# A change to a kernel

A Trainium2 kernel in raw Bass. Each change is traced through the code before it is run; then its result is given, and at the end why.

## The inputs

From the reference program:

~~~python
D_MODEL = 2048
BATCH = 1
SEQ = 256
DEPTH = 1
NSA_HEADS = 16
NSA_KV_GROUPS = 4
NSA_HEAD_DIM = 128
CMP_BLOCK = 32
CMP_STRIDE = 16
SEL_BLOCK = 64
SEL_TOPK = 16
WINDOW = 512
Q_BLOCK = 128
ROPE_THETA = 10000.0
FORCED_SCORE = 1.0e4
SSM_EXPAND = 2
SSM_D_INNER = SSM_EXPAND * D_MODEL
SSM_HEAD_DIM = 64
SSM_HEADS = SSM_D_INNER // SSM_HEAD_DIM
SSM_GROUPS = 8
SSM_STATE = 128
CONV_WIDTH = 4
SSD_CHUNK = 128
XBC_W = SSM_D_INNER + 2 * SSM_GROUPS * SSM_STATE
D_FF = 4 * D_MODEL
EPS = 1e-6
NEG_INF = -1e30
TINY = 1e-30
Q_W = NSA_HEADS * NSA_HEAD_DIM
KV_W = NSA_KV_GROUPS * NSA_HEAD_DIM
NSA_GATE_W = 3 * NSA_HEADS
IN_SIZES = (Q_W, KV_W, KV_W, KV_W, KV_W, KV_W, KV_W, NSA_GATE_W,
            SSM_D_INNER, XBC_W, SSM_HEADS, 2 * D_MODEL)
IN_W = sum(IN_SIZES)
kernel_name = "nsa_mamba2_gated_hybrid_block"
~~~

The reference program's inputs, by name, type and shape:

~~~text
x: float32 [1, 256, 2048]
positions: int32 [1, 256]
norm_mix_w: float32 [1, 2048]
w_in: float32 [1, 2048, 19568]
cmp_pos_k: float32 [1, 32, 128]
cmp_pos_v: float32 [1, 32, 128]
cmp_k_w1: float32 [1, 4096, 128]
cmp_k_w2: float32 [1, 128, 128]
cmp_v_w1: float32 [1, 4096, 128]
cmp_v_w2: float32 [1, 128, 128]
conv_w: float32 [1, 4, 6144]
conv_b: float32 [1, 6144]
dt_bias: float32 [1, 64]
a_log: float32 [1, 64]
ssm_d: float32 [1, 64]
ssm_norm_w: float32 [1, 4096]
w_proj_nsa: float32 [1, 2048, 2048]
w_proj_ssm: float32 [1, 4096, 2048]
w_out: float32 [1, 2048, 2048]
norm_mlp_w: float32 [1, 2048]
w_up: float32 [1, 2048, 8192]
w_down: float32 [1, 8192, 2048]
norm_final_w: float32 [2048]
~~~

## The kernel

This version passes the check below. Parts that the changes do not touch are left out, as marked.

~~~python
from contextlib import ExitStack
import numpy as np
import concourse.bass as bass
from concourse import mybir
F32 = mybir.dt.float32
F32R = mybir.dt.float32r
BF16 = mybir.dt.bfloat16
I32 = mybir.dt.int32
ALU = mybir.AluOpType
ACT = mybir.ActivationFunctionType
AX = mybir.AxisListType
ds = bass.ds
P = 128
S = 256
# ... lines 15 to 17 left out
NG = 4
# ... lines 19 to 26 left out
SH = 64
DI = 4096
XBCW = DI + 2 * SG * P
NC = 512
KT = 16
# ... lines 32 to 40 left out
CN1, CSN, CN2, CCB, CCW, CPK, CPV = 0, 16, 48, 64, 112, 304, 336
C_SMALL, C_KC, C_VC, C_KS, C_VS, C_KW, C_VW, C_AT = 0, 1, 2, 3, 4, 5, 6, 7
# ... lines 43 to 45 left out
C_PB1 = C_L1 + 8
# ... lines 47 to 51 left out
E_U, E_KC, E_VC, E_KS, E_KW, E_AT = 0, 4, 5, 6, 7, 8
# ... lines 53 to 68 left out
def build(nc, a, out):
    ctx = ExitStack()
    with ctx:
        def sb(name, shape, dt=F32, c=ctx):
            return c.enter_context(nc.sbuf_tensor(name, shape, dt))
        def sem(name):
            return ctx.enter_context(nc.semaphore(name))
        acc = [[ctx.enter_context(nc.psum_tensor(f"acc{i}{t}", [P, NC], F32)) for t in range(2)] for i in range(2)]
        TR = [ctx.enter_context(nc.psum_tensor(f"tr{b}", [P, NC], F32)) for b in range(2)]
        X6 = ctx.enter_context(nc.psum_tensor("x6", [P, NC], F32))
        X7 = ctx.enter_context(nc.psum_tensor("x7", [P, NC], F32))
# ... lines 80 to 82 left out
        LAh = sb("LAh", [P, KT, S], F32R)
        LAl = sb("LAl", [P, KT, S], F32R)
        LBh = sb("LBh", [P, KT, S], F32R)
        LBl = sb("LBl", [P, KT, S], F32R)
        GA = sb("GA", [P, 2, D])
        GB = sb("GB", [P, 2, D])
        BCT = sb("BCT", [P, KT, S])
        H = BCT[:, :, :].rearrange("p a b -> p (a b)").rearrange("p (t n) -> p t n", t=2)
        XR = sb("XR", [P, 2, NC])
        Y = sb("Y", [P, 2, NC])
# ... lines 93 to 99 stand in the diff
        DST = sb("DST", [P, SH])
        EA1 = sb("EA1", [P, SH])
        DBC = sb("DBC", [P, SH])
        CWs = sb("CWs", [P, 5, 4])
        SS = sb("SS", [P, 16])
        SS2 = sb("SS2", [P, 2, 4])
        VV = sb("VV", [P, 4])
        RSX = sb("RSX", [P, 4])
# ... lines 108 to 113 stand in the diff
        s_mm = sem("group_multiplied")
        s_acc = sem("chunk_evacuated")
        s_xa = sem("act_half_evacuated")
# ... lines 117 to 128 left out
        s_ss = sem("squares_summed")
# ... lines 130 to 136 left out
        s_dts = sem("dt_steps_dve")
        s_dta = sem("dt_steps_act")
        s_acs = sem("cumulative_sums")
# ... lines 140 to 154 left out
        s_xs = sem("conv_output_ready")
        s_pg = sem("scan_operands_staged")
        s_xd = sem("scan_inputs_ready")
# ... lines 158 to 165 stand in the diff
        s_stc = sem("state_copied")
        s_y0 = sem("first_chunk_product")
        s_y0d = sem("first_chunk_read")
        s_ey = sem("second_chunk_products")
# ... lines 170 to 172 left out
        s_e3 = sem("y_transposed")
        s_e3a = sem("y_read_by_act")
        s_e3d = sem("y_read_by_dve")
# ... lines 176 to 183 left out
        def load_chunk(sp, C, w, k0, c0, n=NC, extra=None):
# ... lines 185 to 191 left out
        def split_hi(act, C, j):
# ... lines 193 to 200 left out
            act.activation(hi[:, sl, :, 0:n], raw[:, sl, :, 0:n], ACT.Copy).then_inc(s_hi, 1)
        def split_lo(dve, C, j):
# ... lines 203 to 205 left out
            dve.tensor_tensor(lo[:, sl, :, 0:n], raw[:, sl, :, 0:n], hi[:, sl, :, 0:n].bitcast(F32),
                              ALU.subtract).then_inc(s_lo, 1)
        def slots(eng, split, C, n, hooks, last=False):
            for s in range(n):
                g = s + LEAD
                if not (last and g >= n):
                    split(eng, C + g // 8, g % 8)
                for h in hooks.get(s, ()):
                    h()
        def mm_chunk(pe, C, par, Lh, Ll, hooks, s0=0, need=None, n=NC):
            if not (isinstance(C, int) and C < 2):
                pe.wait_ge(s_acc, C - 1)
            for j in range(8):
                for (se, v) in (need or {}).get(j, ()):
                    pe.wait_ge(se, v)
                mm_group(pe, 8 * C + j, par, j, Lh, Ll, n)
                for h in hooks.get(s0 + j, ()):
                    h()
# ... lines 224 to 242 left out
        def pe_turn(pe, e, src, ready=(), banks=None, sm=None):
            if banks is None:
                pe_event(pe, e, ready)
            else:
                for (se, v) in ready:
                    pe.wait_ge(se, v)
            for b in range(2):
                for ct in (2 * b, 2 * b + 1):
                    for t in range(2):
                        x = pe.transpose((banks or TR)[b][:, (ct % 2) * S + t * P:(ct % 2) * S + (t + 1) * P],
                                         src[:, t, ct * P:(ct + 1) * P], identf[:, :])
                x.then_inc(sm or s_tr, 1)
        def act_split_t(act, e, Lh, k0, wc=None, banks=None, sm=None, done=None):
            for b in range(2):
                act.wait_ge(sm or s_tr, 2 * e + b + 1)
                for c in range(2):
                    ct = 2 * b + c
                    o = Lh[:, k0 + ct, :] if isinstance(k0, int) else Lh[:, ds(k0 + ct, 1), :]
                    src = (banks or TR)[b][:, c * S:(c + 1) * S]
                    if not isinstance(k0, int):
                        src = src.unsqueeze(1)
                    x = act.activation(o, src, ACT.Copy, scale=wc[:, ct:ct + 1] if wc is not None else 1.0)
                x.then_inc(done or s_tra, 1)
        def dve_split_t(dve, e, Lh, Ll, k0, wc=None, banks=None, sa=None, done=None):
            for b in range(2):
                dve.wait_ge(sa or s_tra, 2 * e + b + 1)
                for c in range(2):
                    ct = 2 * b + c
                    dyn = not isinstance(k0, int)
                    o = Ll[:, ds(k0 + ct, 1), :] if dyn else Ll[:, k0 + ct, :]
                    h = Lh[:, ds(k0 + ct, 1), :] if dyn else Lh[:, k0 + ct, :]
                    src = (banks or TR)[b][:, c * S:(c + 1) * S]
                    if dyn:
                        src = src.unsqueeze(1)
                    if wc is None:
                        x = dve.tensor_tensor(o, src, h.bitcast(F32), ALU.subtract)
                    else:
                        x = dve.scalar_tensor_tensor(o, src, wc[:, ct:ct + 1], h.bitcast(F32), ALU.mult, ALU.subtract)
            x.then_inc(done or s_trd, 1)
        XCT = sb("XCT", [P, 8, S])
        XC = XCT[:, 0:4, :]
# ... lines 284 to 296 left out
        KV = view(NG * S, "p (g s) -> p g s", g=NG)
# ... lines 298 to 300 left out
        W2 = view(2 * HD, "p (n d) -> p n d", n=2)
        ROWS = view(3 * SH, "p (n h) -> p n h", n=3)
        SM = view(2 * SMALL, "p (t n) -> p t n", t=2)
# ... lines 304 to 309 stand in the diff
            return GB[:, t, D - NC + b * S:D - NC + (b + r1 - r0) * S]
        def V_(t, b):
            return V3[:, 2 * t + b, :] if t + b < 2 else GA[:, 1, D - NC:D]
        VCB = GA[0:NCMP, 0, D - NC:D].rearrange("p (g d) -> p g d", g=NG)
        flat_y = Y[:, :, :].rearrange("p t n -> p (t n)")
# ... lines 315 to 336 left out
        def key_cols(b, g):
            return KG[:, g:g + 2, :, b * P:(b + 1) * P]
        post = ExitStack()
# ... lines 340 to 352 stand in the diff
        CBB = flat_th[:, 0:3 * P].rearrange("p (n l) -> p n l", n=3)
# ... lines 354 to 359 stand in the diff
            last = {12: 11, 13: 11}
            return {last.get(s, s): h for s, h in hooks.items()}
        def heads4(x):
            return x.rearrange("p (h d) -> p h d", h=4)
# ... lines 364 to 367 left out
        SMT = Y[0:SMALL, 1, 0:S]
# ... lines 369 to 420 left out
        def _(pool):
            def rms(n, width, o):
                pool.wait_ge(s_ss, n)
# ... lines 424 to 448 left out
            small = [
# ... lines 450 to 459 left out
                (DBC[:, :], a["ssm_d"].partition_broadcast(P)),
# ... lines 461 to 469 left out
            for n, w in enumerate(("cmp_k_w1", "cmp_v_w1")):
                for q in range(4):
                    pool.wait_ge(s_lo, 8 * n + 2 * q + 6)
                    i0, i1 = CMP // 4 * q, CMP // 4 * (q + 1)
                    pool.dma_start(w1v[n][:, :, :].rearrange("p t n -> p (t n)").rearrange("p (i h) -> p i h", i=CMP)[:, i0:i1, :],
# ... lines 475 to 480 stand in the diff
                pool.tensor_copy(CWs[:, 0:4, :], taps[:, :, ds(tile, 4)]).then_inc(s_cw, 1)
                pool.tensor_copy(CWs[:, 4, :], COLS[:, ds(tile + CCB, 4)]).then_inc(s_cw, 1)
            pool.wait_ge(s_kcr, 2)
            pool.wait_ge(s_vcd, 1)
            pool.wait_ge(s_acc, C_AT)
            with pool.Fori(0, NG) as i:
# ... lines 487 to 490 left out
                for kt in range(2):
                    for b in range(2):
                        pool.tensor_copy(VSs[:, kt, b, :], V_(kt, b)[:, ds(HD * i, HD)]).then_inc(s_stage, 1)
                pool.tensor_copy(VCs[0:NCMP, :].unsqueeze(1), VCB[:, ds(i, 1), :]).then_inc(s_stage, 1)
# ... lines 495 to 513 stand in the diff
                    pool.tensor_tensor(heads8(XD[:, t, :]), heads8(XTOK[:, t, :]),
                                       DBC[:, ds(8 * g, 8)].unsqueeze(2).broadcast_to([P, 8, SH]),
# ... lines 516 to 542 stand in the diff
            pool.dma_start(GA[:, 0, :], a["norm_final_w"].partition_broadcast(P)).then_inc(s_wf, 16)
            for n, o in ((1, RS[:, 2:4]), (2, RS[:, 0:2])):
                pool.wait_ge(s_v, n)
                pool.tensor_tensor(o, VV[:, 0:2], mhalf[:, 0:2], ALU.pow).then_inc(s_pow, 1)
        @block.tensor
        def _(pe):
            pe.wait_ge(s_const, 1)
            pe.wait_ge(s_nw, 16)
            pe.transpose(X6[:, 0:16], NAT[0:16, 4, :], identf[0:16, 0:16]).then_inc(s_colp, 1)
            for n in range(4):
                free = [(s_tra, 2 * n - 2), (s_trd, n - 1)] if n > 1 else []
                pe_turn(pe, E_U + n, GA[:, :, NC * n:NC * (n + 1)], [(s_x[n], 16)] + free, banks=UB[n % 2], sm=s_tr)
# ... lines 555 to 577 left out
            def cumsum():
                pe.wait_ge(s_dts, 2)
                da = DA[:, :, :].rearrange("p t h -> p (t h)")
                pe.wait_ge(s_colc, 2)
                pe.matmul(X6[:, 0:P], tri[:, :], da, start=True, stop=True)
                pe.matmul(X6[:, P:2 * P], ones[:, :], da, start=True, stop=True).then_inc(s_acs, 1)
# ... lines 584 to 591 left out
            def compress_k2():
                pe.wait_ge(s_hs, 1)
                pe.wait_ge(s_w2, 32)
                pe.wait_ge(s_dts, 3)
                pe.matmul(X6[0:NG * NCMP, 0:HD], HS[:, :], W2[:, 0, :], start=True, stop=True).then_inc(s_hid, 1)
            def compress_k3():
                pe.wait_ge(s_kcr, 1)
                n = NG * NCMP
                pe.transpose(X6[:, P:P + n], KCN[:, 0, :], identf[0:n, 0:n]).then_inc(s_hid, 1)
            def compress_v2():
                pe.wait_ge(s_hs, 2)
                pe.wait_ge(s_kcr, 2)
                for g in range(NG):
                    x = pe.matmul(X6[0:NCMP, HD * g:HD * (g + 1)], HS[:, NCMP * g:NCMP * (g + 1)], W2[:, 1, :],
# ... lines 606 to 612 stand in the diff
                                             4: [compress_k3], 6: [lambda: compress(1)]})
            mm_chunk(pe, C_VS, 0, LAh, LAl, {0: [compress_v2],
                                             2: [lambda: pe_turn(pe, E_KS, Y, [(s_rope, 1)])]})
            mm_chunk(pe, C_KW, 1, LAh, LAl, {})
            mm_chunk(pe, C_VW, 0, LAh, LAl, {2: [lambda: pe_turn(pe, E_KW, Y, [(s_rope, 2)])]})
            def scores(i, r, e):
# ... lines 619 to 624 left out
                for b in range(2):
                    pe.matmul(X6[:, b * S + P:b * S + S], identb[:, :], maskq[:, :], start=(b == 0), stop=False,
# ... lines 627 to 637 left out
            def turn_probs(i, r, e):
                pe_event(pe, e, [(s_p, 4 * i + r + 1)])
                for b in range(2):
# ... lines 641 to 643 left out
                    pe.transpose(TR[b][:, 384:512], PC[:, b, :], identf[:, :]).then_inc(s_tr, 1)
# ... lines 645 to 654 left out
            for i in range(0, NG):
                C, e = C_AT + 4 * i, E_AT + PER_AT * i
                hooks = {SL_Q: [lambda: pe_turn(pe, e + EQ, Y, [(s_rope, i + 3)])],
                         SL_BC: [lambda: pe_turn(pe, e + EBC, XR, [(s_acc, C + 2)])]}
# ... lines 659 to 664 left out
                for k in range(4):
                    mm_chunk(pe, C + k, (C_AT + k) % 2, LAh, LAl,
                             {s - 8 * k: v for s, v in hooks.items() if s // 8 == k})
            for i in range(0, 2):
# ... lines 669 to 711 stand in the diff
                    for ct in range(4):
                        x = pe.transpose(TR[t][:, ct * P:(ct + 1) * P], XC[:, ct, t * P:(t + 1) * P], identf[:, :])
                    x.then_inc(s_tr, 1)
            def scan_iteration(C, par, e, m, g=None):
                hooks = scan_hooks(g) if g is not None else {}
                hooks[8] = hooks.get(8, []) + [lambda: pe_turn(pe, e, XR, [(s_acc, C + 1)])]
                hooks[15] = [lambda: turn_back(e + 1, m)]
                for k in range(2):
                    mm_chunk(pe, C + k, (par + k) % 2, LAh, LAl, {s - 8 * k: v for s, v in hooks.items() if s // 8 == k})
# ... lines 721 to 723 left out
            for i in range(0, 2):
                for k in range(2):
                    mm_chunk(pe, C_PB1 + 2 * i + k, (C_PB1 + k) % 2, LBh, LBl, {}, need={0: [(s_e3d, 5)]})
# ... lines 727 to 730 left out
            pe.wait_ge(s_acc, C_PB2 - 1)
            for s, (c, j) in enumerate(PAIR):
                if s == 6:
                    pe.wait_ge(s_acc, C_PB2)
                if s == 12:
                    pe.wait_ge(s_e3d, 9)
# ... lines 737 to 756 left out
        def _(act):
# ... lines 758 to 760 left out
            def copy_t(e, o):
                act.wait_ge(s_tr, 2 * e + 1)
                act.activation(o, TR[0][:, :].rearrange("p (a s) -> p a s", a=2) if len(o.shape) == 3 else
                               TR[0][:, :].rearrange("p (a k n) -> p a k n", a=2, k=2), ACT.Copy).then_inc(s_tra, 2)
# ... lines 765 to 771 left out
            def squares_of_x(t):
                for n in range(4):
                    act.wait_ge(s_x[n], 16)
                act.activation(XCT[:, :, :].rearrange("p a s -> p (a s)"), GA[:, t, :], ACT.Square,
                               accum_out=SS[:, t:t + 1])
                act.drain().then_inc(s_ss, 1)
# ... lines 778 to 782 left out
            def copy_small():
                act.wait_ge(s_mm, 8)
                act.activation(SMT[:, :], acc[0][0][0:SMALL, 0:S], ACT.Copy).then_inc(s_smt, 1)
            def gates_dt():
                act.wait_ge(s_rx, 1)
                act.wait_ge(s_smt, 2)
                act.activation(SM[:, 0, :], acc[0][1][:, 0:SMALL], ACT.Copy, scale=RSX[:, 0:1]).then_inc(s_xa, 1)
                act.wait_ge(s_acc, 1)
                act.activation(SM[:, :, 0:3 * NH], SM[:, :, 0:3 * NH], ACT.Tanh, scale=0.5).then_inc(s_dta, 1)
                act.wait_ge(s_small, 16 * N_SMALL)
                act.activation(ROWS[:, 1, :], ROWS[:, 1, :], ACT.Exp).then_inc(s_dta, 1)
            def softplus():
                act.wait_ge(s_dts, 1)
# ... lines 796 to 804 stand in the diff
            def hidden(n, cnt):
                act.wait_ge(s_hid, cnt)
# ... lines 807 to 813 stand in the diff
            slots(act, split_hi, C_VS, 8, {2: [lambda: copy_t(E_KS, key_cols(0, 0))],
                                           7: [lambda: take(C_VS, 0, V_(0, 0))]})
            slots(act, split_hi, C_KW, 8, {7: [lambda: take(C_KW, 1, XR[:, 0, :])]})
            slots(act, split_hi, C_VW, 8, {2: [lambda: copy_t(E_KW, key_cols(1, 0))],
                                           7: [lambda: take(C_VW, 0, V_(0, 1))]})
            def exps(n):
                act.wait_ge(s_nm, n + 1)
                for k in range(4):
                    b = k % 2
                    o = PB[:, S * b:S * (b + 1)] if k < 2 else PB[:, 512 + P * b:512 + P * (b + 1)]
                    src = X6[:, S * b:S * (b + 1)] if k < 2 else X7[:, P * b:P * (b + 1)]
                    act.activation(o, src, ACT.Exp, scale=SCALE, bias=NM[:, k:k + 1], accum_out=SUM[:, k:k + 1])
                act.activation(EC[:, :, :], SCB[:, :, :], ACT.Exp).then_inc(s_ex, 1)
            def copy_probs(e):
                act.wait_ge(s_tr, 2 * e + 1)
                act.activation(PTS[:, 0, :], TR[0][:, :], ACT.Copy).then_inc(s_tra, 2)
            def head_out(h, e):
                act.wait_ge(s_tr, 2 * e + 2)
                act.activation(LBh[:, ds(h, 1), :], TR[0][:, 0:S].unsqueeze(1), ACT.Copy).then_inc(s_tra, 2)
# ... lines 833 to 845 left out
            def conv_tanh(m):
                act.wait_ge(s_cvp, m + 2)
                act.activation(TH[:, :, :], XC[:, :, :], ACT.Tanh).then_inc(s_ct, 1)
            def gate_first(C, par, G, c0):
                take(C, par, G[:, 0, ds(c0, NC)], func=ACT.Tanh, scale=RSX[:, 2:3])
            def gate_second(C, G, c0):
                act.wait_ge(s_acc, C + 1)
                act.activation(G[:, 1, ds(c0, NC)], G[:, 1, ds(c0, NC)], ACT.Tanh, scale=0.5).then_inc(s_gt, 1)
            act.drain().then_inc(s_ex, 1)
            with act.Fori(0, NG) as i:
# ... lines 856 to 871 left out
                slots(act, split_hi, C, 32, hk)
            with act.Fori(0, 2) as i:
                slots(act, split_hi, C_PA + 2 * i, 16, {})
            def take_z(C, par, t):
                take(C, par, ZR[:, 0, :])
                act.wait_ge(s_acc, C + 1)
                act.activation(ZT[:, :, :], ZR[:, :, :], ACT.Tanh, scale=0.5).then_inc(s_zt, 1)
            def token_rows(e):
# ... lines 880 to 905 stand in the diff
                hk[8] = [lambda: conv(e, m)]
                hk[12] = hk.get(12, []) + [lambda: conv_tanh(m)]
                hk[15] = [lambda: take_z(C + 1, (par + 1) % 2, m), lambda: token_rows(e + 1)]
                slots(act, split_hi, C, 16, hk)
# ... lines 910 to 912 left out
            with act.Fori(0, 2) as i:
                slots(act, split_hi, C_PB1 + 2 * i, 16, {})
# ... lines 915 to 917 left out
            hk[15] = [lambda: act_split_t(act, E_PB2, LAh, 0)]
            slots(act, split_hi, C_PB2, 16, hk)
            for n in range(2, 4):
                slots(act, split_hi, C_PB2 + n, 8, {2: [lambda: act_split_t(act, E_PB2 + n - 1, LAh, 4 * n - 4)]})
            def residual_squares(C, n):
                act.wait_ge(s_acc, C + 1)
                for t in range(2):
                    act.activation(XC[:, 2 * t:2 * t + 2, :].rearrange("p a s -> p (a s)"), H[:, t, NC * n:NC * (n + 1)],
                                   ACT.Square, accum_out=SS2[:, t, n:n + 1]).then_inc(s_ss, 1)
# ... lines 927 to 947 left out
            for n in range(2):
                cols = slice(D // 2 * n, D // 2 * (n + 1))
                act.activation(GB[:, 0, cols], GB[:, 0, cols], ACT.Copy, scale=RS[:, 0:1]).then_inc(s_fin[0], 1)
        @block.vector
        def _(dve):
            def take(C, par, o, xa, n=NC):
                dve.wait_ge(s_xa, xa)
                dve.tensor_scalar(o, acc[par][1][:, 0:n], RSX[:, 1:2], None, ALU.mult).then_inc(s_acc, 1)
            def copy_t(e, o):
                dve.wait_ge(s_tr, 2 * e + 2)
                dve.tensor_copy(o, TR[1][:, :].rearrange("p (a s) -> p a s", a=2) if len(o.shape) == 3 else
                                TR[1][:, :].rearrange("p (a k n) -> p a k n", a=2, k=2)).then_inc(s_trd, 1)
            def rope():
# ... lines 961 to 969 left out
                dve.tensor_tensor(Y[:, :, :], Y[:, :, :], T2, ALU.add).then_inc(s_rope, 1)
# ... lines 971 to 1012 left out
            def gates_dt():
                dve.wait_ge(s_rx, 1)
                dve.wait_ge(s_xa, 1)
                dve.tensor_scalar(SM[:, 1, :], acc[0][1][:, SMALL:2 * SMALL], RSX[:, 1:2], None, ALU.mult).then_inc(s_acc, 1)
# ... lines 1017 to 1022 left out
                dve.tensor_tensor(TM[:, 1, :, :], TM[:, 0, :, :], TM[:, 1, :, :], ALU.max).then_inc(s_dts, 1)
            def softplus():
                dve.wait_ge(s_dta, 1)
# ... lines 1026 to 1029 left out
                dve.wait_ge(s_dta, 4)
# ... lines 1031 to 1038 left out
                dve.tensor_tensor(ln, ln, m, ALU.add)
# ... lines 1040 to 1046 left out
                dve.scalar_tensor_tensor(DT[:, :, :], x0, 0.0, ln, ALU.max, ALU.add)
                dve.drain()
                dve.scalar_tensor_tensor(DA[:, :, :], DT[:, :, :], -1.0, ROWS[:, 1, :].unsqueeze(1).broadcast_to([P, 2, SH]),
                                         ALU.mult, ALU.mult).then_inc(s_dts, 1)
            def cumsums():
                dve.wait_ge(s_acs, 1)
# ... lines 1053 to 1061 stand in the diff
                dve.drain()
                q = KV[:, :, :].rearrange("p g (j i) -> p g j i", i=STR)
                for h in range(2):
                    x = dve.tensor_tensor(XP[:, STR * h:STR * (h + 1), :, :].rearrange("p i g j -> p g j i"), q[:, :, h:h + NCMP, :],
                                          COLS[:, c + STR * h:c + STR * (h + 1)].unsqueeze(1).unsqueeze(1).broadcast_to([P, NG, NCMP, STR]),
                                          ALU.add)
                dve.drain().then_inc(s_xp, 1)
            def hidden(n):
                dve.wait_ge(s_hta, n + 1)
                dve.scalar_tensor_tensor(HS[:, :], HT[:, :], 1.0, X7[:, 0:NG * NCMP], ALU.add, ALU.mult).then_inc(s_hs, 1)
            def key_rope():
                n = NG * NCMP
                dve.wait_ge(s_hid, 2)
                dve.tensor_scalar(KCN[:, 0, :], X6[0:n, 0:HD], 0.5, None, ALU.mult)
# ... lines 1076 to 1081 left out
                dve.tensor_tensor(KCN[:, 0, :], KCN[:, 0, :], KCN[:, 1, :], ALU.add).then_inc(s_kcr, 1)
            def key_copy():
                dve.wait_ge(s_hid, 3)
                dve.tensor_copy(KG[:, :, 0, 2 * P:2 * P + NCMP], X6[:, P:P + NG * NCMP].rearrange("p (g j) -> p g j", g=NG)).then_inc(s_kcr, 1)
            def value_copy():
                dve.wait_ge(s_hid, 5)
                dve.tensor_scalar(VCB[:, :, :].rearrange("p g d -> p (g d)"), X6[0:NCMP, :], 0.5, None, ALU.mult).then_inc(s_vcd, 1)
            def take_rope(C, par, xa):
                take(C, par, XR[:, 1, :], xa)
                dve.drain()
                rope()
# ... lines 1093 to 1101 stand in the diff
                                           7: [lambda: take(C_VS, 0, V_(1, 0), C_VS + 1)]})
            slots(dve, split_lo, C_KW, 8, {7: [lambda: take_rope(C_KW, 1, C_KW + 1)]})
            slots(dve, split_lo, C_VW, 8, {2: [lambda: copy_t(E_KW, key_cols(1, 2))],
                                           7: [lambda: take(C_VW, 0, V_(1, 1), C_VW + 1)]})
            def maxima(n):
                dve.wait_ge(s_sc, n + 1)
                dve.tensor_reduce(MX[:, 0:2], X6[:, :].rearrange("p (b k) -> p b k", b=2), AX.X, ALU.max)
                dve.tensor_reduce(MX[:, 2:4], X7[:, 0:S].rearrange("p (b k) -> p b k", b=2), AX.X, ALU.max)
                dve.tensor_tensor(SCB[:, :, :], X7[:, S:S + 2 * NCMP].rearrange("p (t j) -> p t j", t=2), CNEG[:, :, :], ALU.add)
# ... lines 1111 to 1115 left out
                dve.scalar_tensor_tensor(SCB[:, :, :], SCB[:, :, :], SCALE, NM[:, 4:6].unsqueeze(2).broadcast_to([P, 2, NCMP]),
                                         ALU.mult, ALU.add).then_inc(s_nm, 1)
# ... lines 1118 to 1138 left out
            def head_out(h, e):
                dve.wait_ge(s_tra, 2 * e + 2)
                dve.tensor_tensor(LBl[:, ds(h, 1), :], TR[0][:, 0:S].unsqueeze(1), LBh[:, ds(h, 1), :].bitcast(F32),
                                  ALU.subtract).then_inc(s_trd, 1)
# ... lines 1143 to 1150 left out
            def conv_out(m, o):
                dve.wait_ge(s_ct, m + 1)
                dve.scalar_tensor_tensor(o, TH[:, :, :], 1.0, XC[:, :, :], ALU.add, ALU.mult).then_inc(s_xs, 1)
# ... lines 1154 to 1158 left out
            dve.drain().then_inc(s_e3d, 1)
            with dve.Fori(0, NG) as i:
# ... lines 1161 to 1176 left out
                hk.setdefault(SL_BC + 8, []).append(lambda: conv_out(i, BCT[:, ds(4 * i, 4), :]))
                hk.setdefault(27, []).append(lambda: gate_out(GA, NC * i, 2 * i))
                slots(dve, split_lo, C, 32, hk)
            def mult_gate(C, par, cols):
                dve.wait_ge(s_mm, 8 * C + 8)
                for t in range(2):
                    x = dve.tensor_tensor(GA[:, t, cols], acc[par][t][:, :], GA[:, t, cols], ALU.mult)
                x.then_inc(s_acc, 1)
            with dve.Fori(0, 2) as i:
# ... lines 1186 to 1195 stand in the diff
                                  tri[:, :].unsqueeze(1).broadcast_to([P, 2, P]), ALU.mult)
                dve.tensor_copy(CBB[:, 2, :], X7[:, 2 * P:3 * P]).then_inc(s_cbc, 1)
                dve.wait_ge(s_zt, g + 1)
                dve.scalar_tensor_tensor(ZT[:, :, :], ZT[:, :, :], 1.0, ZR[:, :, :], ALU.add, ALU.mult)
                dve.drain()
            def scan_y0(g):
                dve.wait_ge(s_y0, g + 1)
                dve.wait_ge(s_xdd, 2 * g + 2)
                dve.tensor_tensor(Y[:, 0, :], X7[:, :], XD[:, 0, :], ALU.add).then_inc(s_y0d, 1)
            def scan_y1(g):
                dve.wait_ge(s_ey, g + 1)
                YO = XDT[:, 0, :]
                dve.tensor_tensor(heads8(YO), heads8(X6[:, :]),
                                  EA1[:, ds(8 * g, 8)].unsqueeze(2).broadcast_to([P, 8, SH]), ALU.mult)
                dve.tensor_tensor(Y[:, 1, :], X7[:, :], XD[:, 1, :], ALU.add)
                dve.drain()
                dve.tensor_tensor(Y[:, 1, :], Y[:, 1, :], YO, ALU.add)
# ... lines 1213 to 1222 stand in the diff
                    x = dve.tensor_tensor(heads8(XDT[:, c, :]), heads8(XTOK[:, c, :]),
                                          DT[:, c, ds(8 * t, 8)].unsqueeze(2).broadcast_to([P, 8, SH]), ALU.mult)
                x.then_inc(s_trd, 1)
                dve.drain()
                dve.tensor_tensor(heads8(XDS[:, :]), heads8(XDT[:, 0, :]),
                                  DST[:, ds(8 * t, 8)].unsqueeze(2).broadcast_to([P, 8, SH]), ALU.mult).then_inc(s_xd, 1)
            def scan_iteration(C, par, e, m, xa, t, g=None, k0=None):
                hk = scan_hooks(g, k0) if g is not None else {}
                hk[7] = hk.get(7, []) + [lambda: take(C, par, XR[:, 1, :], xa + 1)]
# ... lines 1232 to 1234 left out
                hk[12] = [lambda: conv_out(m, XC[:, :, :])]
                hk[15] = [lambda: take(C + 1, (par + 1) % 2, ZR[:, 1, :], xa + 2), lambda: scan_inputs(t, e + 1)]
                slots(dve, split_lo, C, 16, hk)
            def add_gated(groups, par, cols, o, T):
                dve.wait_ge(s_mm, groups)
                for t in range(2):
                    x = dve.tensor_tensor(T[:, t, :], acc[par][t][:, :], GB[:, t, cols], ALU.mult)
                x.then_inc(s_acc, 1)
                dve.drain()
                return dve.tensor_tensor(GA[:, :, cols] if o is None else o[:, :, :], GA[:, :, cols], T[:, 0:2, :], ALU.add)
            scan_iteration(C_X0, C_X0 % 2, E_X0, 4, XA_X0, 0)
            with dve.Fori(0, 4) as i:
# ... lines 1247 to 1254 stand in the diff
                add_gated(groups, (C_PB2 + n) % 2, slice(NC * n, NC * n + NC), MG[n % 2], MG[n % 2]).then_inc(s_mg, 1)
            hk = last_hooks(scan_hooks(7, 12))
            hk[13] = hk.get(13, []) + [lambda: merge(0, 8 * C_PB2 + 14)]
            hk[15] = [lambda: dve_split_t(dve, E_PB2, LAh, LAl, 0), lambda: merge(1, 8 * C_PB2 + 16)]
            slots(dve, split_lo, C_PB2, 16, hk)
            for n in range(2, 4):
                slots(dve, split_lo, C_PB2 + n, 8, {2: [lambda: dve_split_t(dve, E_PB2 + n - 1, LAh, LAl, 4 * n - 4)],
                                                    7: [lambda: merge(n, 8 * (C_PB2 + n) + 8)]})
            def add_residual(C, par, n):
                dve.wait_ge(s_mm, 8 * C + 8)
                for t in range(2):
                    x = dve.tensor_tensor(H[:, t, NC * n:NC * (n + 1)], acc[par][t][:, :], H[:, t, NC * n:NC * (n + 1)], ALU.add)
                x.then_inc(s_acc, 1)
# ... lines 1268 to 1275 left out
            def row_variance(n):
                dve.wait_ge(s_ss, n)
                dve.tensor_reduce(SS[:, 0:2], SS2[:, :, :], AX.X, ALU.add)
                dve.drain()
                dve.tensor_scalar(VV[:, 0:2], SS[:, 0:2], 1.0 / D, EPS, ALU.mult, ALU.add).then_inc(s_v, 1)
            row_variance(SS_WO)
            dve.wait_ge(s_pow, 10)
            def mlp_rows(C, par, xa):
                dve.wait_ge(s_xa, xa)
                dve.tensor_scalar(XR[:, 1, :], acc[par][1][:, :], RS[:, 3:4], 0.0, ALU.mult, ALU.max).then_inc(s_acc, 1)
                dve.drain()
                dve.tensor_tensor(Y[:, :, :], XR[:, :, :], XR[:, :, :], ALU.mult).then_inc(s_ff, 1)
# ... lines 1288 to 1333 left out
~~~

## The check

Each version is built for the chip and then run in the instruction-level simulator with its race detector on. The run must end, and the outputs must be finite and agree with the reference within bounds. A version can fail by a data race, a semaphore race, a deadlock, NaN or inf, wrong values, a read of memory that it has not written, or a refusal by the build. The simulator fills memory that was never written with NaN and refuses most reads of bytes that still belong to an earlier tile.

## Change 1, to the kernel above

~~~diff
--- before.py
+++ after.py
@@ -93,7 +93,6 @@
         COLS = sb("COLS", [P, 368])
         identf = sb("identf", [P, P])
         tri = sb("tri", [P, P])
-        DAh = sb("DAh", [P, 2, SH], F32R)
         DT = sb("DT", [P, 2, SH])
         DA = sb("DA", [P, 2, SH])
         ACS = sb("ACS", [P, 2, SH])
@@ -108,6 +107,7 @@
         RS = sb("RS", [P, 4])
         mhalf = sb("mhalf", [P, 4])
         inv = sb("inv", [P, 4])
+        acs_rows = nc.dram_tensor("acs_rows", (SH * S,), F32).ap()
         s_raw = [sem(f"raw{i}") for i in range(RING)]
         s_hi = sem("hi_done")
         s_lo = sem("lo_done")
@@ -158,8 +158,11 @@
         s_xdd = sem("skip_term_ready")
         s_cb = sem("cb_products")
         s_cbc = sem("cb_copied")
-        s_dk = sem("decay_sums")
-        s_pl = sem("steps_spread")
+        s_att = sem("cumulative_sums_transposed")
+        s_atc = sem("cumulative_rows_copied")
+        s_ato = sem("cumulative_rows_stored")
+        s_row = sem("cumulative_rows_spread")
+        s_na = sem("negative_sums_staged")
         s_dx = sem("decay_ready")
         s_w = sem("scan_weights_ready")
         s_st = sem("state_product")
@@ -304,6 +307,7 @@
         TM = view(10 * SH, "p (n t h) -> p n t h", n=5, t=2)
         ANG = view(3 * SH, "p (n h) -> p n h", n=3)
         KK = view(3 * SH, "p (n h) -> p n h", n=3)
+        ACST = Y[0:SH, 1, S:2 * S]
         RR = Y[:, 0, 0:6 * SH].rearrange("p (f n h) -> p f n h", f=2, n=3)
         def QT(r0, r1):
             t, b = r0 // 2, r0 % 2
@@ -340,13 +344,9 @@
         XTOK = sb("XTOK", [P, 2, NC], c=post)
         XDT = sb("XDT", [P, 2, NC], c=post)
         XDS = Y[:, 1, :]
-        BTg = Y[:, 0, 0:S]
-        CTg = sb("CTg", [P, S], c=post)
-        SU = sb("SU", [P, P], F32R, c=post)
-        MH = sb("MH", [P, NC], F32R, c=post)
-        ML = sb("ML", [P, NC], F32R, c=post)
         NWs = sb("NWs", [P, 4], c=post)
-        W = sb("W", [P, 4, NC], c=post)
+        NAs = sb("NAs", [P, 2, 8], c=post)
+        W = sb("W", [P, 8, 2, P], c=post)
         ZT = sb("ZT", [P, 2, NC], c=post)
         post.close()
         flat_th = TH.rearrange("p a s -> p (a s)")
@@ -354,6 +354,7 @@
         ST = flat_th[:, NC:2 * NC]
         XD = XTOK
         MG = (Y, XR)
+        PT = XC.rearrange("p a s -> p (a s)").rearrange("p (t n) -> p t n", t=2)
         ZR = XR
         block = ctx.enter_context(nc.Block())
         def last_hooks(hooks):
@@ -475,6 +476,8 @@
                                    a[w].rearrange("(i d) h -> d i h", d=P)[:, i0:i1, :]).then_inc(s_w1[n], 16)
             for n, w in enumerate(("cmp_k_w2", "cmp_v_w2")):
                 pool.dma_start(W2[:, n, :], a[w]).then_inc(s_w2, 16)
+            pool.wait_ge(s_atc, 1)
+            pool.dma_start(acs_rows.rearrange("(h l) -> h l", h=SH), ACST).then_inc(s_ato, 16)
             def stage_conv(m, tile):
                 pool.wait_ge(s_cvp, m + 1)
                 taps = COLS[:, CCW:CCW + 192].rearrange("p (i t) -> p i t", i=4)
@@ -495,19 +498,13 @@
                 stage_conv(i, 32 + 4 * i)
             def stage_scan(g):
                 pool.wait_ge(s_e3d, g + 1)
-                pool.tensor_copy(BTg[:, :].unsqueeze(1), BCT[:, ds(g, 1), :]).then_inc(s_pg, 1)
-                pool.tensor_copy(CTg[:, :].unsqueeze(1), BCT[:, ds(g + 8, 1), :]).then_inc(s_pg, 1)
                 pool.tensor_copy(NWs[:, :], COLS[:, ds(4 * g + CSN, 4)]).then_inc(s_pg, 1)
-            def spread(g, b):
-                c, hb = b // 2, b % 2
-                if b:
-                    pool.wait_ge(s_dk, 4 * g + b)
-                for o, da in ((MH, DAh), (ML, DA)):
-                    v = da[:, c, ds(8 * g + 4 * hb, 4)]
-                    if da is DAh:
-                        v = v.bitcast(F32)
-                    pool.tensor_tensor(heads4(o[:, :]), tri[:, :].unsqueeze(1).broadcast_to([P, 4, P]),
-                                       v.unsqueeze(2).broadcast_to([P, 4, P]), ALU.mult).then_inc(s_pl, 1)
+            def load_rows(g):
+                if not (isinstance(g, int) and g == 0):
+                    pool.wait_ge(s_ey, g)
+                pool.tensor_scalar(NAs[:, :, :], ACS[:, :, ds(8 * g, 8)], -1.0, None, ALU.mult).then_inc(s_na, 1)
+                pool.dma_start(W[:, :, :, :].rearrange("p h c l -> p (h c l)"),
+                               acs_rows[ds(8 * S * g, 8 * S)].partition_broadcast(P)).then_inc(s_row, 16)
             def skip_term(g, e):
                 pool.wait_ge(s_trd, e + 1)
                 for t in range(2):
@@ -516,27 +513,21 @@
                                        ALU.mult).then_inc(s_xdd, 1)
             pool.wait_ge(s_trd, E_X0)
             pool.wait_ge(s_tra, 2 * E_X0)
-            pool.tensor_scalar(SU[:, :], tri[:, :], -1.0, 1.0, ALU.mult, ALU.add)
-            pool.drain()
+            pool.wait_ge(s_ato, 16)
             def scan_iteration(t, m, e):
-                if not (isinstance(t, int) and t == 0):
-                    for b in (1, 2, 3):
-                        spread(t - 1, b)
                 stage_conv(m, 4 * t)
+                load_rows(t)
                 if not (isinstance(t, int) and t == 0):
                     rms(2 + 2 * t, NC, RS[:, 0:2])
                 stage_scan(t)
-                spread(t, 0)
                 skip_term(t, e + 1)
             scan_iteration(0, 4, E_X0)
             with pool.Fori(0, 4) as i:
                 scan_iteration(1 + i, 5 + i, E_L1 + 2 * i)
             with pool.Fori(0, 3) as i:
                 scan_iteration(5 + i, 9 + i, E_L2 + 2 * i)
-            for b in (1, 2, 3):
-                spread(7, b)
             rms(18, NC, RS[:, 0:2])
-            pool.wait_ge(s_pg, 24)
+            pool.wait_ge(s_ey, 8)
             for t in range(2):
                 pool.dma_start(H[:, t, :], x_rows[:, t, :]).then_inc(s_hr, 16)
             pool.wait_ge(s_mg, 4)
@@ -606,7 +597,12 @@
                                   start=True, stop=True)
                 x.then_inc(s_hid, 1)
             mm_chunk(pe, C_KC, 1, LAh, LAl, {0: [turn_small], 1: [turn_columns], 6: [cumsum]})
-            mm_chunk(pe, C_VC, 0, LAh, LAl, {2: [lambda: pe_turn(pe, E_KC, XR, [(s_acc, C_KC + 1)])],
+            def turn_cumsums():
+                pe.wait_ge(s_dts, 3)
+                for t in range(2):
+                    x = pe.transpose(X6[0:SH, S + t * P:S + (t + 1) * P], ACS[:, t, :], identf[:, :])
+                x.then_inc(s_att, 1)
+            mm_chunk(pe, C_VC, 0, LAh, LAl, {0: [turn_cumsums], 2: [lambda: pe_turn(pe, E_KC, XR, [(s_acc, C_KC + 1)])],
                                              6: [lambda: compress(0)]})
             mm_chunk(pe, C_KS, 1, LAh, LAl, {0: [compress_k2],
                                              2: [lambda: pe_turn(pe, E_VC, XR, [(s_acc, C_VC + 1)])],
@@ -669,43 +665,36 @@
                 for k in range(2):
                     mm_chunk(pe, C_PA + 2 * i + k, (C_PA + k) % 2, LBh, LBl, {}, need={7: [(s_trd, E_X0)]})
             def scan_cb(g):
-                pe.wait_ge(s_pg, 3 * g + 3)
                 pe.wait_ge(s_e3d, g + 1)
+                BTg, CTg = BCT[:, g, :], BCT[:, g + 8, :]
                 pe.transpose(X7[:, 2 * P:3 * P], BTg[:, 0:P], identf[:, :])
                 for c in range(2):
                     x = pe.matmul(X7[:, c * P:(c + 1) * P], BTg[:, c * P:(c + 1) * P], CTg[:, c * P:(c + 1) * P],
                                   start=True, stop=True)
                 x.then_inc(s_cb, 1)
-            def scan_decay(g, b):
-                pe.wait_ge(s_pl, 8 * g + 2 * b + 2)
-                if b:
-                    pe.wait_ge(s_dx, 4 * g + b)
-                pe.matmul(X6[:, :], SU[:, :], MH[:, :], start=True, stop=False)
-                pe.matmul(X6[:, :], SU[:, :], ML[:, :], start=False, stop=True).then_inc(s_dk, 1)
             def scan_state(g):
                 pe.wait_ge(s_cbc, g + 1)
                 pe.wait_ge(s_xd, g + 1)
                 pe.matmul(X7[:, :], CBB[:, 2, :], XDS[:, :], start=True, stop=True).then_inc(s_st, 1)
             def scan_y(c):
                 for h in range(8):
-                    x = pe.matmul(X7[:, h * SH:(h + 1) * SH], W[:, 2 * c + h // 4, (h % 4) * P:(h % 4 + 1) * P],
+                    x = pe.matmul(X7[:, h * SH:(h + 1) * SH], W[:, h, c, :],
                                   XDT[:, c, h * SH:(h + 1) * SH], start=True, stop=True)
                 return x
             def scan_y0(g):
                 pe.wait_ge(s_stc, g + 1)
-                pe.wait_ge(s_w, 4 * g + 2)
+                pe.wait_ge(s_w, 2 * g + 1)
                 scan_y(0).then_inc(s_y0, 1)
             def scan_y1(g):
                 pe.wait_ge(s_y0d, g + 1)
-                pe.wait_ge(s_w, 4 * g + 4)
-                pe.matmul(X6[:, :], CTg[:, P:S], ST[:, :], start=True, stop=True)
+                pe.wait_ge(s_w, 2 * g + 2)
+                pe.matmul(X6[:, :], BCT[:, g + 8, P:S], ST[:, :], start=True, stop=True)
                 scan_y(1).then_inc(s_ey, 1)
             def scan_turn_y(g):
                 pe_turn(pe, None, Y, [(s_yn, g + 1)], banks=(X6, X7), sm=s_e3)
             def scan_hooks(g):
-                return {0: [lambda: scan_cb(g), lambda: scan_decay(g, 0)], 2: [lambda: scan_decay(g, 1)],
-                        3: [lambda: scan_state(g)], 4: [lambda: scan_decay(g, 2)], 5: [lambda: scan_y0(g)],
-                        6: [lambda: scan_decay(g, 3)], 8: [lambda: scan_y1(g)], 12: [lambda: scan_turn_y(g)]}
+                return {0: [lambda: scan_cb(g)], 3: [lambda: scan_state(g)], 5: [lambda: scan_y0(g)],
+                        8: [lambda: scan_y1(g)], 12: [lambda: scan_turn_y(g)]}
             def turn_back(e, m):
                 pe_event(pe, e, [(s_xs, m + 2)])
                 for t in range(2):
@@ -796,9 +785,10 @@
                 act.activation(TM[:, 2, :, :], TM[:, 1, :, :], ACT.Exp, scale=-1.0).then_inc(s_dta, 1)
                 act.drain()
                 act.activation(TM[:, 3, :, :], TM[:, 2, :, :], ACT.Ln, bias=1.0).then_inc(s_dta, 1)
+            def copy_cumsums():
+                act.wait_ge(s_att, 1)
+                act.activation(ACST, X6[0:SH, S:2 * S], ACT.Copy).then_inc(s_atc, 1)
             def decay_ends():
-                act.wait_ge(s_acs, 1)
-                act.activation(DAh[:, :, :], DA[:, :, :], ACT.Copy).then_inc(s_dta, 1)
                 act.wait_ge(s_dts, 3)
                 act.activation(DST[:, :], DST[:, :], ACT.Exp).then_inc(s_dta, 1)
                 act.activation(EA1[:, :], ACS[:, 1, :], ACT.Exp).then_inc(s_dta, 1)
@@ -807,7 +797,7 @@
                 act.activation(HT[:, :], X7[:, 0:NG * NCMP], ACT.Tanh, scale=0.5).then_inc(s_hta, 1)
             slots(act, split_hi, C_SMALL, 8, {0: [lambda: squares_of_x(0)], 1: [lambda: squares_of_x(1)], 7: [copy_small]})
             slots(act, split_hi, C_KC, 8, {1: [gates_dt], 2: [softplus], 6: [sines], 7: [lambda: take(C_KC, 1, XR[:, 0, :])]})
-            slots(act, split_hi, C_VC, 8, {0: [decay_ends], 2: [lambda: copy_t(E_KC, KV[:, 0:2, :])], 6: [lambda: hidden(0, 1)],
+            slots(act, split_hi, C_VC, 8, {0: [decay_ends, copy_cumsums], 2: [lambda: copy_t(E_KC, KV[:, 0:2, :])], 6: [lambda: hidden(0, 1)],
                                            7: [lambda: take(C_VC, 0, XR[:, 0, :])]})
             slots(act, split_hi, C_KS, 8, {2: [lambda: copy_t(E_VC, KV[:, 0:2, :])], 6: [lambda: hidden(1, 4)],
                                            7: [lambda: take(C_KS, 1, XR[:, 0, :])]})
@@ -880,26 +870,31 @@
                 for t in range(2):
                     act.wait_ge(s_tr, 2 * e + t + 1)
                     act.activation(XTOK[:, t, :], TR[t][:, :], ACT.Copy).then_inc(s_tra, 1)
-            def scan_exp(g, b):
-                act.wait_ge(s_dk, 4 * g + b + 1)
-                act.activation(W[:, b, :], X6[:, :], ACT.Exp).then_inc(s_dx, 1)
+            def scan_exp(g, c):
+                act.wait_ge(s_na, g + 1)
+                act.wait_ge(s_row, 16 * g + 16)
+                for h in range(8):
+                    x = act.activation(W[:, h, c, :], W[:, h, c, :], ACT.Exp, bias=NAs[:, c, h:h + 1])
+                x.then_inc(s_dx, 1)
             def scan_state(g):
                 act.wait_ge(s_st, g + 1)
                 act.activation(ST[:, :], X7[:, :], ACT.Copy).then_inc(s_stc, 1)
             def scan_squares(g):
                 act.wait_ge(s_yg, g + 1)
                 for t in range(2):
-                    act.activation(W[:, t, :], Y[:, t, :], ACT.Square, accum_out=SS[:, t:t + 1]).then_inc(s_ss, 1)
+                    act.activation(ZT[:, t, :], Y[:, t, :], ACT.Square, accum_out=SS[:, t:t + 1]).then_inc(s_ss, 1)
             def scan_norm(g):
                 act.wait_ge(s_pow, g + 2)
                 for t in range(2):
                     x = act.activation(Y[:, t, :], Y[:, t, :], ACT.Copy, scale=RS[:, t:t + 1])
                 act.drain().then_inc(s_yn, 1)
+            def scan_split(g, k0):
+                act.wait_ge(s_pg, g + 1)
+                act_split_t(act, g, LBh, k0, NWs, banks=(X6, X7), sm=s_e3, done=s_e3a)
             def scan_hooks(g, k0):
-                return {0: [lambda: scan_exp(g, 0)], 2: [lambda: scan_exp(g, 1)], 3: [lambda: scan_state(g)],
-                        4: [lambda: scan_exp(g, 2)], 6: [lambda: scan_exp(g, 3)], 9: [lambda: scan_squares(g)],
-                        10: [lambda: scan_norm(g)],
-                        12: [lambda: act_split_t(act, g, LBh, k0, NWs, banks=(X6, X7), sm=s_e3, done=s_e3a)]}
+                return {0: [lambda: scan_exp(g, 0)], 1: [lambda: scan_exp(g, 1)],
+                        3: [lambda: scan_state(g)], 9: [lambda: scan_squares(g)],
+                        10: [lambda: scan_norm(g)], 12: [lambda: scan_split(g, k0)]}
             def scan_iteration(C, par, e, m, g=None, k0=None):
                 hk = scan_hooks(g, k0) if g is not None else {}
                 hk[7] = [lambda: take(C, par, XR[:, 0, :])]
@@ -1053,9 +1048,6 @@
                 dve.tensor_copy(ACS[:, :, :].rearrange("p t h -> p (t h)"), X6[:, 0:P])
                 dve.drain()
                 dve.tensor_tensor(DST[:, :], X6[:, P:P + SH], ACS[:, 0, :], ALU.subtract).then_inc(s_dts, 1)
-            def low_steps():
-                dve.wait_ge(s_dta, 5)
-                dve.tensor_tensor(DA[:, :, :], DA[:, :, :], DAh[:, :, :].bitcast(F32), ALU.subtract)
             def blocks(n, e, c):
                 copy_t(e, KV[:, 2:4, :])
                 dve.wait_ge(s_tra, 2 * e + 2)
@@ -1093,9 +1085,10 @@
             slots(dve, split_lo, C_SMALL, 8, {})
             slots(dve, split_lo, C_KC, 8, {1: [gates_dt], 2: [columns, angles], 3: [softplus],
                                            4: [lambda: reduce_angles(0)], 5: [lambda: reduce_angles(1)], 6: [cumsums], 7: [lambda: take(C_KC, 1, XR[:, 1, :], C_KC + 1)]})
-            slots(dve, split_lo, C_VC, 8, {1: [low_steps], 2: [lambda: blocks(0, E_KC, CPK)], 6: [lambda: hidden(0)],
+            slots(dve, split_lo, C_VC, 8, {2: [lambda: blocks(0, E_KC, CPK)], 6: [lambda: hidden(0)],
                                            7: [lambda: take(C_VC, 0, XR[:, 1, :], C_VC + 1)]})
             dve.wait_ge(s_sin, 4)
+            dve.wait_ge(s_ato, 16)
             slots(dve, split_lo, C_KS, 8, {1: [key_rope], 2: [lambda: blocks(1, E_VC, CPV)], 5: [key_copy],
                                            6: [lambda: hidden(1)], 7: [lambda: take_rope(C_KS, 1, C_KS + 1)]})
             slots(dve, split_lo, C_VS, 8, {1: [value_copy], 2: [lambda: copy_t(E_KS, key_cols(0, 2))],
@@ -1186,10 +1179,15 @@
                 C = C_PA + 2 * i
                 slots(dve, split_lo, C, 16, {7: [lambda: mult_gate(C, C_PA % 2, ds(2 * NC * i, NC))],
                                              15: [lambda: mult_gate(C + 1, (C_PA + 1) % 2, ds(2 * NC * i + NC, NC))]})
-            def scan_w(g, b):
-                dve.wait_ge(s_dx, 4 * g + b + 1)
-                dve.tensor_tensor(heads4(W[:, b, :]), heads4(W[:, b, :]),
-                                  CBB[:, b // 2, :].unsqueeze(1).broadcast_to([P, 4, P]), ALU.mult).then_inc(s_w, 1)
+            def scan_w(g, c):
+                dve.wait_ge(s_dx, 2 * g + c + 1)
+                for hb in range(2):
+                    v = W[:, 4 * hb:4 * hb + 4, c, :]
+                    x = dve.scalar_tensor_tensor(v, v, 1.0, CBB[:, c, :].unsqueeze(1).broadcast_to([P, 4, P]), ALU.min, ALU.mult)
+                x.then_inc(s_w, 1)
+            def scan_split(g, k0):
+                dve.wait_ge(s_pg, g + 1)
+                dve_split_t(dve, g, LBh, LBl, k0, NWs, banks=(X6, X7), sa=s_e3a, done=s_e3d)
             def scan_first(g):
                 dve.wait_ge(s_cb, g + 1)
                 dve.tensor_tensor(CBB[:, 0:2, :], X7[:, 0:2 * P].rearrange("p (c l) -> p c l", c=2),
@@ -1213,10 +1211,8 @@
                 dve.drain()
                 dve.scalar_tensor_tensor(Y[:, :, :], Y[:, :, :], 0.5, ZT[:, :, :], ALU.mult, ALU.mult).then_inc(s_yg, 1)
             def scan_hooks(g, k0):
-                return {0: [lambda: scan_first(g)], 1: [lambda: scan_w(g, 0)],
-                        3: [lambda: scan_w(g, 1)], 5: [lambda: scan_w(g, 2), lambda: scan_y0(g)],
-                        7: [lambda: scan_w(g, 3)], 8: [lambda: scan_y1(g)],
-                        13: [lambda: dve_split_t(dve, g, LBh, LBl, k0, NWs, banks=(X6, X7), sa=s_e3a, done=s_e3d)]}
+                return {0: [lambda: scan_first(g)], 1: [lambda: scan_w(g, 0)], 3: [lambda: scan_w(g, 1)], 5: [lambda: scan_y0(g)], 8: [lambda: scan_y1(g)],
+                        13: [lambda: scan_split(g, k0)]}
             def scan_inputs(t, e):
                 dve.wait_ge(s_tra, 2 * e + 2)
                 for c in range(2):
@@ -1247,8 +1243,8 @@
                 scan_iteration(C_L1 + 2 * i, C_L1 % 2, E_L1 + 2 * i, 5 + i, XA_X0 + 2 + 2 * i, i + 1, i, 4 * i)
             with dve.Fori(0, 2) as i:
                 C = C_PB1 + 2 * i
-                slots(dve, split_lo, C, 16, {7: [lambda: add_gated(8 * C + 8, C_PB1 % 2, ds(2 * NC * i, NC), None, W[:, 2:4, :])],
-                                             15: [lambda: add_gated(8 * C + 16, (C_PB1 + 1) % 2, ds(2 * NC * i + NC, NC), None, W[:, 2:4, :])]})
+                slots(dve, split_lo, C, 16, {7: [lambda: add_gated(8 * C + 8, C_PB1 % 2, ds(2 * NC * i, NC), None, PT)],
+                                             15: [lambda: add_gated(8 * C + 16, (C_PB1 + 1) % 2, ds(2 * NC * i + NC, NC), None, PT)]})
             with dve.Fori(0, 3) as i:
                 scan_iteration(C_L2 + 2 * i, C_L2 % 2, E_L2 + 2 * i, 9 + i, XA_X0 + 10 + 2 * i, i + 5, i + 4, 4 * i)
             def merge(n, groups):
~~~

### Trace

**1. Diff in order.**
- DAh is removed. DRAM acs_rows (16384 fp32) is added. s_dk and s_pl go; s_att, s_atc, s_ato, s_row and s_na come.
- ACST = Y[0:64, 1, 256:512]. BTg, CTg, SU, MH and ML go. NAs is [P,2,8], W becomes [P,8,2,P], and PT is a view of XC.
- Pool: stores ACST; stages only NWs (s_pg once per g); `load_rows` replaces `spread`; the H loads wait on s_ey 8.
- PE: `turn_cumsums` into X6 columns 256..511; `scan_cb` and `scan_y1` read BCT; `scan_decay` is gone; s_w thresholds become 2g+1 and 2g+2.
- ACT: `copy_cumsums`, in-place `scan_exp` with a bias, squares into ZT, a `scan_split` wait.
- DVE: `low_steps` removed, an s_ato wait, `scan_w` with min and mult, `scan_split`, PT as the temporary in PB1.

**2. Transposed sums.** `turn_cumsums` waits s_dts 3. DVE raises 1 in gates_dt, 2 at DA and 3 after the DST subtraction, with a drain after the ACS copy, so ACS is written and DVE's X6 reads are over. Each transpose takes [128,64] to [64,128], and columns 256..383 and 384..511 stay in one bank. ACT reads them after s_att. The next PE write to X6 shown is compress_k2, which waits s_hs 1. That needs s_hta 1, issued by ACT after `copy_cumsums` on a FIFO engine. No two engines meet in X6 here.

**3. Does ACST collide inside Y?** SMT is columns 0..255 of row 1 and RR is row 0, columns 0..383, so both are disjoint from it. The first full write of Y shown is take_rope in C_KS. DVE passes `dve.wait_ge(s_ato, 16)` before all C_KS slots, after the store has landed. Some aliases of flat_y (lines 315 to 336) are left out, so nothing is claimed of them.

**4. Can the s_ato wait close a cycle?** Pool needs s_lo up to 8+6+6 = 20 for its last w1 load, then s_atc 1. ACT raises s_atc in its C_VC slot 0. That needs s_att, which PE raises after group 16, needing s_dts 3 from DVE's C_KC slot 6. DVE reaches s_ato only after its C_VC slots, so it has supplied all of these. PE's compress(0) needs w1 loads that precede the store in Pool order. No cycle.

**5. Removed increments.** s_dta now ends at 6 instead of 7. The DVE waits shown are 1 and 4; `low_steps`, the wait for 5, is gone. DST and EA1 are incremented after ACT's wait on s_dts 3 and used in the scan far later. The printed waits stay satisfiable.

**6. DRAM layout.** The row for head h has 256 values, with l = 128c + l'. Group g takes elements 2048g to 2048g+2047: g=0 is heads 0..7, g=3 is 24..31, g=7 is 56..63, ending at 16384. W as `p (h c l)` has 8·2·128 = 2048 elements, the same order. Pool waits s_ato 16 before the first load, which the Trainium skill's page on DMA bandwidth and descriptors requires for a DMA that reads what another wrote.

**7. Arithmetic.** W[s,h,c,l] = exp(acs[l] − acs[s]), since NAs is −ACS on partition s. For l ≥ s that is the decay which the triangular product formerly gave. For l < s the exponent is positive and may overflow. Does 0·inf appear? `ALU.min` with 1.0 comes first, then the product with CBB, which is masked by tri: inf becomes 1 and 1·0 = 0. On the diagonal the exponent is 0. A possible inf sits only in W between two instructions; the input scale is not printed, so whether it occurs cannot be told. It cannot reach an output.

**8. W reuse.** load_rows(g) waits s_ey ≥ g. For g=1 this is scan_y1(0)'s last matmul, which follows scan_y0(0) in PE order. g=5 waits for 5, after group 4 in L2's first trip; g=7 waits for 7. PE's matmuls waited on s_w, which waited on s_dx, so ACT's and DVE's uses are over too, NAs included. ACT waits s_na g+1 and s_row 16g+16, with only one such DMA in flight. The s_dx counts are 2g+1 and 2g+2, as `scan_w` awaits. scan_y0 and scan_y1 await s_w 2g+1 and 2g+2, which also match.

**9. Does the early load hit attention buffers?** W sits in `post`, now at another offset, and is written by DMA at once. Pool first waits s_trd E_X0 and s_tra 2·E_X0, so every earlier turn and head_out evacuation is done; those follow PE's use of probabilities and values. The overlaid allocations are left out. No printed late reader contradicts it.

**10. Pool order.** Trip t=1: stage_conv(5) needs conv 4, done in X0. load_rows(1) needs s_ey 1, at L1 slot 8, whose needs (s_row 16, s_na 1) came in trip 0. rms(4) then serves scan_norm at slot 10, and stage_scan(1) needs s_e3d 2 from slot 13. skip_term needs the slot 15 turn. Middle trip t=4 is alike. After the last trip, rms(18) precedes the s_ey 8 wait. Nothing PE needs before slot 8 waits behind load_rows.

**11. BCT read directly.** s_e3d 1 is raised before the attention loop, so alone it does not prove that BCT is written. However, PE has already run turn_back(.., 4), which waits s_xs 6 and hence conv_out of the BCT tiles and of XC. B is 0..7 and C is 8..15, fp32 as before. H aliases BCT; its DMA waits s_ey 8, after the last BCT read in scan_y1(7). The index g must be a Python int on PE; its visible loops are `range`, though lines 721 to 723 are not shown.

**12. X6 and X7 after scan_decay.** scan_cb's s_e3d g+1 covers DVE's split of g−1 from both banks, and DVE had waited for ACT's. X6 is next written by scan_y1 and read by DVE, then rewritten after s_yn. X7 goes cb, s_cbc, state, s_stc, y0, s_y0d, y1. All ordered.

**13. NWs and ZT.** Both splits now wait s_pg g+1, replacing the wait PE used to hold. Pool rewrites NWs after s_e3d. Squares into ZT wait s_yg, raised by ZT's last reader; take_z at slot 15 is on ACT itself, behind the drain in `scan_norm`.

**14. PT.** In PB1, Pool may already be loading W for t=5, so a temporary in W would race; PT avoids that. XC's last PE reader is the turn in L1's last slot 15, and DVE's scan_inputs waits s_tra after it. The next conv follows DVE's L2 slot 7 take, after the PT reads. PT is [P,2,512], matching `T[:, t, :]`, with a drain between write and read.

**15. Space and operands.** The post allocations shrink by several KiB. ACT reads PSUM and writes SBUF, and Pool touches only SBUF and DRAM. The two SBUF inputs of `scan_w` both start at partition 0.

**16. Weighing.** No printed line yields a certain fault. The riskiest new access is the W load while older data is in use, closed by `pool.wait_ge(s_ey, g)` and, for g = 0, by the s_trd and s_tra waits. What remains is unseen aliases of Y and overflow in the masked half of W. The forecast is a pass.

Verdict before the run: it passes the check (chance of passing: 76 in 100).

### Result

The version produced NaN or inf.

~~~text
NonfiniteError: dt.float32@W_set:[[2048, 128], [1, 128]]_acted has 206 nonfinite elements, 1.25732421875%
~~~

## Trying a fix

The message names an activation's output view, partition step 2048 with 128 elements of step 1. 2048 is the row of `W`, 8·2·128, so the write is one head and chunk in `scan_exp`; 206 of 128·128 = 16384 elements are 1.257 per cent. With `bias=NAs[:, c, h:h + 1]` the exponent is acs[l] − acs[s]. `DA` is negative, so for l < s it is positive and `ACT.Exp` overflows. Step 7 left this open and relied on `ALU.min` in `scan_w`, which runs only after the infinity has been written and reported. The new in-place Exp set it off. The exponent must be capped at 0 before Exp. On ACT, Relu of acs[s] − acs[l], then Exp with scale −1, does so without another semaphore; `NAs` must then hold +ACS.

~~~diff
--- before.py
+++ after.py
@@ -503,5 +503,5 @@
                 if not (isinstance(g, int) and g == 0):
                     pool.wait_ge(s_ey, g)
-                pool.tensor_scalar(NAs[:, :, :], ACS[:, :, ds(8 * g, 8)], -1.0, None, ALU.mult).then_inc(s_na, 1)
+                pool.tensor_copy(NAs[:, :, :], ACS[:, :, ds(8 * g, 8)]).then_inc(s_na, 1)
                 pool.dma_start(W[:, :, :, :].rearrange("p h c l -> p (h c l)"),
                                acs_rows[ds(8 * S * g, 8 * S)].partition_broadcast(P)).then_inc(s_row, 16)
@@ -875,6 +875,7 @@
                 act.wait_ge(s_row, 16 * g + 16)
                 for h in range(8):
-                    x = act.activation(W[:, h, c, :], W[:, h, c, :], ACT.Exp, bias=NAs[:, c, h:h + 1])
-                x.then_inc(s_dx, 1)
+                    act.activation(W[:, h, c, :], W[:, h, c, :], ACT.Relu, scale=-1.0, bias=NAs[:, c, h:h + 1])
+                act.drain()
+                act.activation(W[:, :, c, :], W[:, :, c, :], ACT.Exp, scale=-1.0).then_inc(s_dx, 1)
             def scan_state(g):
                 act.wait_ge(s_st, g + 1)
~~~

Relu gives max(acs[s] − acs[l], 0), so Exp sees at most 0 and yields 1 above the mask and the old decay elsewhere; the mask still zeroes the rest. The drain orders the two ACT passes, `s_dx` still rises once per chunk, and no space is added. The risks are how the build treats Relu and the three-dimensional view, and a second fault, such as a race over an alias of Y, that the early stop hid. Chance of passing: 80 in 100.

The patched version passed the check.

The run confirms that the patched version ends clean under the check; it was not run on a chip. The patch cures the fault: no exponent of the Exp is positive. It gives up nothing that the change set out to do, at the price of an extra pass and a drain on ACT. `NAs` now holds plain sums, and `ALU.min` in `scan_w` has become redundant. The cap could also sit on DVE, with one more semaphore.

## Why change 1 failed

The deciding rule comes from the list of failures in the check, read with the message, which names an activation's output: a nonfinite value that an activation writes on the way fails the run, even if a later instruction masks it.

Before the change, the product of `SU` (1 − tri) with tri·da protected these lines. It sums da over s < k ≤ l, which is zero for l < s.

By the code a chip would likely be unharmed if the overflow comes out as inf: the min makes it 1, and 1 times 0 gives 0. This was not run.

The trace in hindsight. Step 7 is the one that decided wrongly. It found the positive exponents and "may overflow", then closed with "It cannot reach an output". That assumed the check looks only at outputs, although the check lists NaN or inf as a failure of its own beside wrong values. Step 16 repeated the overflow as a leftover and still forecast a pass.

Step 7 was right that the printed lines do not tell whether inf occurs, but they do show the risk. The exponent sums softplus steps times exponentials over up to 127 positions, for 64 heads and two chunks, and no printed line bounds it before Exp. The placement of `ALU.min` with 1.0 after the Exp itself signalled that values above 1 were expected. That made overflow the leading risk.

Step 14 names the wrong load. The load for t=5 waits for s_ey 5, which `scan_y1(4)` raises only in L2, after PB1, as step 8 has it. The load that a temporary in `W` could meet in PB1 is the one for t=4, which waits for s_ey 4 from L1's last trip. The conclusion that PT avoids a race holds.

The count in step 5, s_dta ending at 6 instead of 7, stands on recount, as do the s_w and s_dx thresholds in step 8. The patched version leaves both sets of counts as they were.

To carry over. When a masked decay is rebuilt as the exp of a difference of cumulative sums, check the exponent's sign in the masked half. Where it can be large and positive, bound it before the Exp, by a clamp or by a mask on the exponent, since this check rejects an inf that a later min and mask would erase.
